# A change to a kernel

A Trainium2 kernel in raw Bass. Each change is traced through the code before it is run; then its result is given, and at the end why.

## The inputs

From the reference program:

~~~python
D_MODEL = 1024
BATCH = 1
SEQ = 2048
DEPTH = 1
DEC_BATCH = 8
DEC_SEQ = 8
PAST_LEN = 16384
PAGE_SIZE = 128
N_MIXERS = 2
SSM_WIDTH = D_MODEL // 2
SSM_GROUP = 16
SSM_GROUPS = SSM_WIDTH // SSM_GROUP
SSM_STATE = 64
SGU_WIDTH = D_MODEL
SGU_HEADS = 8
SGU_HEAD_DIM = SGU_WIDTH // SGU_HEADS
CHUNK = 128
N_EXPERT_GROUPS = 4
EXPERTS_PER_GROUP = 4
N_EXPERTS = N_EXPERT_GROUPS * EXPERTS_PER_GROUP
TOP_K = 2
D_EXPERT = D_MODEL // 4
EPS = 1e-6
kernel_name = "hybrid_s5_sgu_hmoe_step"
_drawn_inputs = setup_inputs
def setup_inputs(seed: int = 0) -> dict:
    key = jax.random.key(seed)
    ks = jax.random.split(key, 32)
    f32 = jnp.float32
    n = jnp.arange(SSM_STATE, dtype=f32)
    return {
        "x_prompt": _normal(ks[0], (BATCH, SEQ, D_MODEL), 1.0),
        "x_sample": _normal(ks[1], (DEC_BATCH, DEC_SEQ, D_MODEL), 1.0),
        "state_ssm_re": _normal(ks[2], (DEC_BATCH, SSM_GROUPS, SSM_STATE), 0.1),
        "state_ssm_im": _normal(ks[3], (DEC_BATCH, SSM_GROUPS, SSM_STATE), 0.1),
        "norm_mix": 1.0 + _normal(ks[4], (DEPTH, D_MODEL), 0.05),
        "norm_ffn": 1.0 + _normal(ks[5], (DEPTH, D_MODEL), 0.05),
        "norm_final": 1.0 + _normal(ks[6], (D_MODEL,), 0.05),
        "ssm_w_in": _normal(ks[7], (D_MODEL, SSM_WIDTH), D_MODEL ** -0.5),
        "ssm_lambda_re": -0.5 + _normal(ks[8], (SSM_GROUPS, SSM_STATE), 0.01),
        "ssm_lambda_im": math.pi * n[None, :] + _normal(ks[9], (SSM_GROUPS, SSM_STATE), 0.01),
        "ssm_log_step": jax.random.uniform(ks[10], (SSM_GROUPS,), f32, math.log(1e-3), math.log(1e-1)),
        "ssm_b_re": _normal(ks[11], (SSM_GROUPS, SSM_STATE, SSM_GROUP), (2 * SSM_GROUP) ** -0.5),
        "ssm_b_im": _normal(ks[12], (SSM_GROUPS, SSM_STATE, SSM_GROUP), (2 * SSM_GROUP) ** -0.5),
        "ssm_c_re": _normal(ks[13], (SSM_GROUPS, SSM_GROUP, SSM_STATE), (2 * SSM_STATE) ** -0.5),
        "ssm_c_im": _normal(ks[14], (SSM_GROUPS, SSM_GROUP, SSM_STATE), (2 * SSM_STATE) ** -0.5),
        "ssm_d": 1.0 + _normal(ks[15], (SSM_GROUPS, SSM_GROUP), 0.1),
        "ssm_w_out": _normal(ks[16], (SSM_WIDTH, 2 * D_MODEL), SSM_WIDTH ** -0.5),
        "sgu_w_in": _normal(ks[17], (D_MODEL, 2 * SGU_WIDTH), D_MODEL ** -0.5),
        "sgu_norm_g": 1.0 + _normal(ks[18], (SGU_WIDTH,), 0.05),
        "sgu_norm_b": _normal(ks[19], (SGU_WIDTH,), 0.02),
        "sgu_w_s": _normal(ks[20], (SGU_HEADS, CHUNK, CHUNK), CHUNK ** -0.5),
        "sgu_b_s": 1.0 + _normal(ks[21], (SGU_HEADS, CHUNK), 0.1),
        "sgu_w_out": _normal(ks[22], (SGU_WIDTH, D_MODEL), SGU_WIDTH ** -0.5),
        "moe_router_group": _normal(ks[23], (DEPTH, D_MODEL, N_EXPERT_GROUPS), D_MODEL ** -0.5),
        "moe_router_expert": _normal(ks[24], (DEPTH, D_MODEL, N_EXPERTS), D_MODEL ** -0.5),
        "moe_w_gate": _normal(ks[25], (DEPTH, N_EXPERTS, D_MODEL, D_EXPERT), D_MODEL ** -0.5),
        "moe_w_up": _normal(ks[26], (DEPTH, N_EXPERTS, D_MODEL, D_EXPERT), D_MODEL ** -0.5),
        "moe_w_down": _normal(ks[27], (DEPTH, N_EXPERTS, D_EXPERT, D_MODEL), D_EXPERT ** -0.5),
    }
def setup_inputs(seed=0):
    import zlib
    import numpy as np
    out = dict(_drawn_inputs(seed))
    spreads = {}
    factors = {}
    for name, (base, spread) in spreads.items():
        noise = np.random.default_rng([zlib.crc32(name.encode()), seed]).standard_normal(out[name].shape)
        drawn = base * np.exp(spread * noise) if base else spread * noise
        out[name] = jnp.asarray(drawn.astype(out[name].dtype))
    for name, factor in factors.items():
        out[name] = (out[name] * factor).astype(out[name].dtype)
    return out
~~~

## The kernel

This version passes the check below. Parts that the changes do not touch are left out, as marked.

~~~python
from contextlib import ExitStack
import concourse.bass as bass
from concourse import mybir
F32 = mybir.dt.float32
I32 = mybir.dt.int32
U32 = mybir.dt.uint32
F32R = mybir.dt.float32r
ALU = mybir.AluOpType
ACT = mybir.ActivationFunctionType
AX = mybir.AxisListType.X
ds = bass.ds
P = 128
D = 1024
SEQ, DECB, DECS = 2048, 8, 8
L = 8
NCH = DECB + SEQ // L
NP_CH = SEQ // L
NT = NCH * L
KD = D // P
W = 512
G, GC, ST = 32, 16, 64
PR = G // 2
CB = W // P
TT = -(-NT // P)
TF = NT // P
LAST = NT - TF * P
NG, NEG, NE = 4, 4, 16
DE = 256
SLOTS = (2 * NT + NE * (P - 1)) // P
EPS = 1e-6
INV_2PI = 0.15915494309189535
ROUND = 12582912.0
PI_HI, PI_MID, PI_LO = 6.28125, 0.0019350051879882812, 3.0199159819e-07
PI_IN = 3.1415925
RSQRT_SEED = 1597463007.0
EW = KD * 2 * DE + (DE // P) * D
CUTS, UP_CUTS = 3, 2
CW = EW // CUTS
PIECES = KD + 1
END = (4, 8, 9)
FULL = 2 * NT // P
GAP = 1024
C_EXP, C_AT, C_NEXT, C_COL = (i * SLOTS for i in range(4))
# ... lines 44 to 50 stand in the diff
NQ = 1 + NG
TA = 1 + 2 * L
HALF = NP_CH // 2
FILLS = 1 + 2 * (G // 4)
K_AT, TURN_AT, E_DVE = 11, 13, 5
RING = 8
AHEAD = 4
BIG = 65536.0
def hybrid_kernel(nc, x_rows, x_first, x_cols, s0, par, bc_in, d_in, gmix, gffn, gfin, w_in, w_out, w_route,
                  w_gu, w_dn, y_out, st_out):
    yD = nc.dram_tensor("y_by_block", (CB, P, 8, NCH), F32, kind="Internal").ap()
    x2D = nc.dram_tensor("x_mid", (NT, D), F32, kind="Internal").ap()
    sumD = nc.dram_tensor("x_sums", (NT, D), F32, kind="Internal").ap()
    tabD = nc.dram_tensor("records", (P * COLS, REC), F32, kind="Internal").ap()
    outer = ExitStack()
    with outer:
        scope = [outer]
        def sb(name, shape, dt=F32):
            return scope[0].enter_context(nc.sbuf_tensor(name, shape, dt))
        def sem(name):
            return outer.enter_context(nc.semaphore(name))
        def cut(ap, n):
            return ap[0:n]
        pbig = outer.enter_context(nc.psum_tensor("pbig", [P, 8, 512], F32))
        ident = sb("ident", [P, P])
        ones = sb("ones", [P, P])
        upper = sb("upper", [P, P])
        low = sb("low", [P, D + COLS * REC])
        gl_b = low[:, 0:D]
        tab = low[:, D:D + COLS * REC].rearrange("p (c w) -> p c w", w=REC)
        xrow = [low[:, b * D:(b + 1) * D] for b in range(2)]
        recs = sb("recs", [P, SLOTS, REC])
        rr = sb("rr", [P, TT])
        gf_p = sb("gf_p", [P, KD])
        ctrl = sb("ctrl", [1, 4 * SLOTS], I32)
        power = sb("power", [P, 1])
        gst = ExitStack()
# ... lines 88 to 148 left out
        logit = sb("logit", [P, TT, 20])
        late = sb("late", [P, 2, TT])
        eid = sb("eid", [P, 2, TT])
        place = sb("place", [P, 2, TT])
        high = sb("high", [P, 2, TT])
        tokf = sb("tokf", [P, TT])
        tokB = sb("tokB", [P, TT])
        desc = sb("desc", [P, 4])
        R1 = [sb(f"R1{i}", [P, TT]) for i in range(2)]
# ... lines 158 to 171 left out
        ssq = sb("ssq", [P, TT])
        nv = sb("nv", [P, 8])
        nvi = sb("nvi", [P, 2], I32)
        R3 = [sb(f"R3{i}", [P, TT, 4]) for i in range(2)]
        R1 += [sb(f"R1{i}", [P, TT]) for i in range(2, 4)]
        Q = [sb(f"Q{i}", [P, MOST, NQ, 4]) for i in range(3)]
        peak = [sb(f"peak{i}", [P, MOST, NQ]) for i in range(2)]
        top = [sb(f"top{i}", [P, MOST, NQ]) for i in range(2)]
        gap5 = sb("gap5", [P, MOST, NQ])
        S3 = sb("S3", [P, MOST, 3, NG])
        sel = sb("sel", [P, TT, 3])
        EX = sb("EX", [P, 2, TT, NE])
        EP = sb("EP", [P, TT, NE])
        EE = sb("EE", [P, TT, NE])
        at_rec = sb("at_rec", [P, 2, TT], U32)
        rec = sb("rec", [P, 2, TT, REC])
# ... lines 188 to 217 left out
        names = """par_in gm_in bc_in win0 win1 win2 win3 win4 win5 win6 win7 rt_in gl_in dch act_small c_g1 c_pool eps_set ld_done
# ... lines 219 to 223 left out
            dchd exp_d consts tab_set tab_clear d_ready pos_done pos_read idx_done tab_in tab_first tab_ready tot_done words_set words_done ctl_done exp_in rec_set
            gat0 gat1 gat2 gat3 xgt_done xgt_evac xgt_lo gu_done h_done sl_done ht_done ht_evac hi_split lo_split dn_done dn_evac wts0 wts1 wts2
ag0 ag1 ag2 ag3 as0 as1 as2 as3 os0 os1 os2 os3 acc_sq mean_set root_set fo_done_e ht_hi""".split()
        S = {n: sem(n) for n in names}
# ... lines 228 to 238 left out
            def go(self, ins):
                self.n += 1
                ins.then_inc(self.s, 1)
# ... lines 242 to 247 left out
        def _(sp):
# ... lines 249 to 315 left out
            def rows_of(t):
                return P if t < TF else LAST
# ... lines 318 to 330 left out
            sp.dma_start(tabD.rearrange("(p c) w -> p c w", p=P), tab[:, :, :]).then_inc(S["tab_clear"], 16)
# ... lines 332 to 336 left out
            for t in range(TT):
                c_store(t)
                if t + 2 < TT:
                    c_load(t + 2)
            sp.wait_ge(S["tab_in"], 16 * 2 * TT)
            table = tabD.rearrange("(p c) w -> p c w", p=P)
            sp.dma_start(tab[:, 0:1, :], table[:, 0:1, :]).then_inc(S["tab_first"], 16)
            sp.dma_start(tab[:, 1:COLS, :], table[:, 1:COLS, :]).then_inc(S["tab_ready"], 16)
            for q in range(2):
                sp.wait_ge(S[f"gat{q}"], 16)
# ... lines 347 to 352 left out
        def _(pool):
# ... lines 354 to 365 left out
            def cmul(ore, oim, are, aim, bre, bim, ta, tb):
                ch(pool.tensor_tensor(ta, are, bre, ALU.mult))
                ch(pool.tensor_tensor(ore, aim, bim, ALU.mult))
                ch(pool.tensor_tensor(ore, ta, ore, ALU.subtract))
# ... lines 370 to 379 left out
            for h in (slice(0, hp), slice(hp, PR)):
# ... lines 381 to 389 left out
                ch(pool.tensor_tensor(lim, ta, lim, ALU.subtract))
# ... lines 391 to 424 left out
            def b_mix(r):
# ... lines 426 to 428 left out
                pool.tensor_tensor(z[b][:, 1, :], r1[b][:, 1, :], r2[q][:, 0, :], ALU.subtract).then_inc(S["z_done"], 1)
            def b_states(r):
# ... lines 431 to 435 left out
                pool.tensor_tensor(Sp[b][:, 0, DECB + 1:NCH + 1], z[b][:, 0, :], r2[q][:, 1, :], ALU.subtract).then_inc(S["sp_done"], 1)
# ... lines 437 to 448 left out
            def c_copy(t, part):
                b, rows = t % 2, P if t < TF else LAST
# ... lines 451 to 464 left out
            pool.iota(tokf[:, :], [[P, TT]], base=0, channel_multiplier=1, allow_small_or_imprecise_dtypes=True).then_inc(S["consts"], 1)
            pool.iota(tokB[:, :], [[P, TT]], base=int(BIG), channel_multiplier=1, allow_small_or_imprecise_dtypes=True).then_inc(S["consts"], 1)
            pool.iota(slotc[:, :], [[0, 1]], base=0, channel_multiplier=1, allow_small_or_imprecise_dtypes=True).then_inc(S["consts"], 1)
            def file_rows(t, batch):
                rows = P if t < TF else LAST
                pool.wait_ge(S["idx_done"], batch + 1)
                for c in range(2):
                    pool.indirect_dma_start(tabD, bass.IndirectOffsetOnAxis(ap=at_rec[0:rows, c, t:t + 1], axis=0),
                                            rec[0:rows, c, t, :], None).then_inc(S["tab_in"], 16)
            c_copy(0, 1)
            for part in range(2):
                c_copy(1, part)
            ch(pool.memset(tab[:, :, :], 0.0))
            pool.iota(tab[:, :, SUM_AT:OUT_AT + 1].bitcast(U32), [[0, COLS], [0, 2]], base=int(BIG), channel_multiplier=0).then_inc(S["tab_set"], 1)
            for t in range(2, 15):
                for part in range(2):
                    c_copy(t, part)
            pool.wait_ge(S["tab_clear"], 16)
            for t in range(0, 4):
                file_rows(t, 0)
            for part in range(2):
                c_copy(15, part)
            for t in range(4, 7):
                file_rows(t, 0)
            for part in range(2):
                c_copy(16, part)
            for n, (lo, hi) in enumerate(BATCHES[1:]):
                for t in range(lo, hi):
                    file_rows(t, n + 1)
            pool.wait_ge(S["rl_evac"], TT)
            pool.wait_ge(S["st_stored"], 16)
            pool.wait_ge(S["dchc"], NC * TT)
            for b in range(2):
                pool.wait_ge(S[f"x2_st{b}"], 32 * (TF // 2 + 1 - b))
            pool.wait_ge(S["tab_first"], 16)
            recs_u = recs[:, :, :].bitcast(U32)
            def fetch(t):
                if t == 1:
                    pool.wait_ge(S["tab_ready"], 16)
                    pool.wait_ge(S["ctl_done"], 1)
                col = pool.value_load(ctrl[0:1, C_COL + t:C_COL + t + 1], min_val=0, max_val=REC * (COLS - 1)) if t else 0
                pool.tensor_copy(recs[:, t, :], tab[:, :, :].rearrange("p c w -> p (c w)")[:, ds(col, REC)]).then_inc(S["rec_set"], 1)
# ... lines 507 to 520 stand in the diff
                pool.indirect_dma_start(xg[t % RING][:, :], None, sumD,
                                        bass.IndirectOffsetOnAxis(ap=recs_u[:, t, OUT_AT:OUT_AT + 1], axis=0),
                                        bounds_check=NT - 1, oob_is_err=False).then_inc(S[f"ag{t % 4}"], 16)
            def sum_scatter(t):
                pool.wait_ge(S["dn_evac"], t + 1)
                pool.indirect_dma_start(sumD, bass.IndirectOffsetOnAxis(ap=recs_u[:, t, SUM_AT:SUM_AT + 1], axis=0), xg[t % RING][:, :], None,
                                        bounds_check=NT - 1, oob_is_err=False).then_inc(S[f"as{t % 4}"], 16)
            def root(t):
                pool.wait_ge(S["acc_sq"], t + 1)
                if t >= 2:
                    pool.wait_ge(S["fo_done_e"], t - 1)
                b = t % 2
                pool.tensor_scalar(emean[:, b:b + 1], ess[:, b:b + 1], 1.0 / D, EPS, ALU.mult, ALU.add).then_inc(S["mean_set"], 1)
                pool.wait_ge(S["mean_set"], t + 1)
                pool.tensor_tensor(eroot[:, b:b + 1], emean[:, b:b + 1], power[:, :], ALU.pow).then_inc(S["root_set"], 1)
            def out_scatter(t):
                pool.wait_ge(S["fo_done_e"], t + 1)
                pool.indirect_dma_start(y_out, bass.IndirectOffsetOnAxis(ap=recs_u[:, t, OUT_AT:OUT_AT + 1], axis=0), fo[t % 4][:, :], None,
                                        bounds_check=NT - 1, oob_is_err=False).then_inc(S[f"os{t % 4}"], 16)
            def step(s):
                if s >= 4:
                    sum_gather(s)
                if s >= 2:
                    sum_scatter(s - 2)
                if s >= 3:
                    out_scatter(s - 3)
                gather(s + AHEAD)
                if s >= 2:
                    root(s - 2)
            def drain(s, n):
                for k in range(s, n + 3):
                    if k < n:
                        sum_gather(k)
                    if k - 2 < n - 4:
                        sum_scatter(k - 2)
                    if k == n + 1:
                        root(k - 2)
# ... lines 558 to 578 left out
        def _(act):
# ... lines 580 to 583 left out
            act.activation(sm[:, 4, :], sm[:, 1, :], ACT.Exp, scale=float(L)).then_inc(S["act_small"], 1)
# ... lines 585 to 656 left out
            def c_y_hi(t, part):
                b, rows = t % 2, P if t < TF else LAST
# ... lines 659 to 676 left out
            def c_gate(t):
                rows = P if t < TF else LAST
# ... lines 679 to 684 left out
            def c_square(t):
                b, rows = t % 2, P if t < TF else LAST
                act.wait_ge(S["x2_done"], t + 1)
                act.activation(sg[0:rows, :], x2[b][0:rows, :], ACT.Square, accum_out=ssq[0:rows, t:t + 1]).then_inc(S["ssq_done"], 1)
            def c_turned(t):
                rows = P if t < TF else LAST
# ... lines 691 to 696 left out
            def c_routed(t):
                rows = P if t < TF else LAST
# ... lines 699 to 702 left out
            def exps(n):
                lo, hi = BATCHES[n]
                act.wait_ge(S["exp_in"], 2 * n + 1)
                act.activation(R3[1][:, lo:hi, :], R3[0][:, lo:hi, :], ACT.Exp).then_inc(S["exp_d"], 1)
                act.wait_ge(S["exp_in"], 2 * n + 2)
                act.activation(R1[2][:, lo:hi], sel[:, lo:hi, 2], ACT.Exp).then_inc(S["exp_d"], 1)
            def cut_hi(to, c):
                if c < UP_CUTS:
                    for k in range(4 * c, 4 * c + 4):
                        act.activation(WH[:, ds(to + k * 2 * DE, 2 * DE)], WR[:, k * 2 * DE:(k + 1) * 2 * DE], ACT.Copy,
                                       scale=gf_p[:, k:k + 1]).then_inc(S["hi_split"], 1)
                else:
                    act.activation(WH[:, ds(to + c * CW, CW)], WR[:, c * CW:(c + 1) * CW], ACT.Copy).then_inc(S["hi_split"], 1)
            c_y_hi(0, 1)
            for part in range(2):
                c_y_hi(1, part)
            for t in range(TT):
                c_gate(t)
                if t >= 1:
                    c_turned(t - 1)
                if t - 1 in ROUTE_A:
                    exps(ROUTE_A.index(t - 1))
                if t >= 1:
                    c_routed(t - 1)
                c_square(t)
                if t + 2 < TT:
                    for part in range(2):
                        c_y_hi(t + 2, part)
                if 4 <= t < 4 + CUTS:
                    act.wait_ge(S[f"wts{t - 4}"], 16)
                    cut_hi(EW, t - 4)
            c_turned(TF)
            c_routed(TF)
            exps(3)
            act.wait_ge(S["ctl_done"], 1)
            def e_x(s, b):
                if not early(s):
                    act.wait_ge(S["gu_done"], s - 1)
                for n in range(2):
                    act.wait_ge(S["xgt_done"], 2 * s + n + 1)
                    act.activation(xgH[b][:, 4 * n:4 * n + 4, :], pbig[:, 4 + n, :].rearrange("p (a m) -> p a m", a=4), ACT.Copy).then_inc(S["xgt_evac"], 1)
            def e_silu(s, b):
                act.wait_ge(S["gu_done"], s + 1)
                if not early(s, 1):
                    act.wait_ge(S["h_done"], s)
                act.activation(sl[:, :], pbig[:, 6, 0:DE], ACT.Silu, scale=recs[:, s, ROOT:ROOT + 1]).then_inc(S["sl_done"], 1)
            def e_ht_hi(s, b):
                act.wait_ge(S["ht_done"], s + 1)
                if not early(s):
                    act.wait_ge(S["dn_done"], s)
                act.activation(hTH[b][:, :, :], pbig[:, 7, 0:2 * P].rearrange("p (a m) -> p a m", a=2), ACT.Copy).then_inc(S["ht_hi"], 1)
            def e_square(s, b, r):
                act.wait_ge(S["dn_evac"], s + 1)
                if not early(s, 1):
                    act.wait_ge(S["acc_sq"], s)
                if not early(s):
                    act.wait_ge(S["root_set"], s - 1)
                act.activation(pbig[:, 2:4, :], xg[r][:, :].rearrange("p (a m) -> p a m", a=2), ACT.Square,
                               accum_out=ess[:, b:b + 1]).then_inc(S["acc_sq"], 1)
            def e_words(s):
                return (act.value_load(ctrl[0:1, ds(C_NEXT + s, 1)], min_val=0, max_val=EW),
                        act.value_load(ctrl[0:1, ds(C_EXP + s, 1)], min_val=0, max_val=NE - 1))
            def e_cut(s, to, e, cs):
                with act.If(to != SKIP):
                    for c in cs:
                        act.wait_ge(S[f"wts{c}"], e * 16 + 32)
                        if not early(s, 1):
                            act.wait_ge(S["gu_done"] if c < UP_CUTS else S["dn_done"], s if c < UP_CUTS else s + 1)
                        act.wait_ge(S["ctl_done"], 1)
                        cut_hi(to, c)
            def e_act(s, r, before):
                b, now = r % 2, e_words(s)
                e_silu(s, b)
                e_x(s + 1, 1 - b)
                if not early(s):
                    e_square(s - 2, b, (r - 2) % RING)
                e_ht_hi(s, b)
                if before is not None:
                    e_cut(s - 1, *before, (2,))
                e_cut(s, *now, (0, 1))
                return now
            def e_last(s, before):
                b = s % 2
                e_square(s - 2, b, (s - 2) % RING)
# ... lines 787 to 790 left out
            def e_rest(s, before):
# ... lines 792 to 796 left out
                else:
# ... lines 798 to 806 left out
                    act.nop()
# ... lines 808 to 813 left out
        def _(pe):
# ... lines 815 to 925 left out
            def c_proj(t, ns, ks=range(CB)):
                b, rows = t % 2, P if t < TF else LAST
                for n in ns:
                    if n == 2 or t == 0:
                        pe.wait_ge(S["ys_lo"], 2 * t + 1)
                    if t == 0:
                        pe.wait_ge(S["w2_lo"], (2, 3, 0, 1).index(n) + 1)
                    else:
                        pe.wait_ge(S["sig_done" if n >= 2 else "x2_done"], 2 * t - 3 + n if n >= 2 else t)
                    for k in ks:
                        if k == CB - 1:
                            pe.wait_ge(S["ys_lo"], 2 * t + 2)
                        pe.matmul(pbig[0:rows, n, :], ysH[b][:, k, 0:rows], w2H[n][:, k, :], start=(k == 0), stop=False)
                        pe.matmul(pbig[0:rows, n, :], ysH[b][:, k, 0:rows], w2L[n][:, k, :], start=False, stop=False)
                        mm = pe.matmul(pbig[0:rows, n, :], ysL[b][:, k, 0:rows], w2H[n][:, k, :], start=False, stop=(k == CB - 1))
                    if k == CB - 1:
                        mm.then_inc(S["a_done"], 1)
            def c_turn(t):
                b, rows = t % 2, P if t < TF else LAST
                pe.wait_ge(S["x2_done"], t + 1)
                for n in range(2):
                    if t >= 1:
                        pe.wait_ge(S["xt_evac"], 2 * t - 1 + n)
                    for k in range(4):
                        mm = pe.transpose(pbig[:, 4 + n, k * P:k * P + rows], x2[b][0:rows, (4 * n + k) * P:(4 * n + k + 1) * P],
                                          ident[0:rows, 0:rows])
                    mm.then_inc(S["xt_done"], 1)
            def c_logit(t):
                rows = P if t < TF else LAST
                pe.wait_ge(S["xt_evac"], 2 * t + 2)
                if t >= 1:
                    pe.wait_ge(S["rl_evac"], t)
                for k in range(KD):
                    mm = pe.matmul(pbig[0:rows, 6, 0:20], xnT[:, k, 0:rows], wr_sb[:, k, :], start=(k == 0), stop=(k == KD - 1))
                mm.then_inc(S["rl_done"], 1)
            def positions(n):
                lo, hi = BATCHES[n]
                pe.wait_ge(S["d_ready"], n + 1)
                if n >= 1:
                    pe.wait_ge(S["pos_read"], n)
                out = pbig[:, 7, 0:(hi - lo) * NE]
                pe.matmul(out, upper[:, :], EE[:, lo:hi, :].rearrange("p t e -> p (t e)"), start=True, stop=False)
                pe.matmul(out, ones[:, :], EP[:, lo:hi, :].rearrange("p t e -> p (t e)"), start=False, stop=True).then_inc(S["pos_done"], 1)
            for t in range(TT):
                if t == 0:
                    c_proj(0, (2, 3, 0, 1), range(CB - 1))
                    c_proj(0, (2, 3, 0, 1), (CB - 1,))
# ... lines 973 to 992 stand in the diff
            pe.matmul(pbig[:, 0, 0:NE], ones[:, :], EE[:, TF, :], start=True, stop=False)
            pe.matmul(pbig[:, 0, 0:NE], ones[:, :], EP[:, TF, :], start=False, stop=True).then_inc(S["tot_done"], 1)
            pe.wait_ge(S["words_set"], 1)
            for c in range(4):
                mm = pe.matmul(pbig[0:1, 1, c * SLOTS:(c + 1) * SLOTS], words_f[:, c:c + 1], ident[:, 0:SLOTS], start=True, stop=True)
            mm.then_inc(S["words_done"], 1)
            pe.wait_ge(S["ctl_done"], 1)
            pe.nop().then_inc(S["dn_done"], 1)
            def e_turn(s, r):
                pe.wait_ge(S[f"gat{r % 4}"], 4 * (s - r % 4) + 16)
                for n in range(2):
                    if not early(s, 1):
                        pe.wait_ge(S["xgt_evac"], 2 * s - 1 + n)
                        pe.wait_ge(S["xgt_lo"], 2 * s - 1 + n)
                    for k in range(4):
                        mm = pe.transpose(pbig[:, 4 + n, k * P:(k + 1) * P], xg[r][:, (4 * n + k) * P:(4 * n + k + 1) * P], ident[:, :])
                    mm.then_inc(S["xgt_done"], 1)
            def e_up(s, b, off, e):
                pe.wait_ge(S["xgt_evac"], 2 * s + 2)
                if not early(s, 1):
                    pe.wait_ge(S["h_done"], s)
                pe.wait_ge(S["lo_split"], e * PIECES + KD)
                pe.wait_ge(S["ctl_done"], 1)
                for k in range(KD):
                    w = ds(off + k * 2 * DE, 2 * DE)
                    pe.matmul(pbig[:, 6, :], xgH[b][:, k, :], WH[:, w], start=(k == 0), stop=False)
                    pe.matmul(pbig[:, 6, :], xgH[b][:, k, :], WL[:, w], start=False, stop=False)
                pe.wait_ge(S["xgt_lo"], 2 * s + 2)
                for k in range(KD):
                    mm = pe.matmul(pbig[:, 6, :], xgL[b][:, k, :], WH[:, ds(off + k * 2 * DE, 2 * DE)], start=False, stop=(k == KD - 1))
                mm.then_inc(S["gu_done"], 1)
            def e_hturn(s, b):
                pe.wait_ge(S["h_done"], s + 1)
                if not early(s, 1):
                    pe.wait_ge(S["ht_evac"], s)
                for k in range(2):
# ... lines 1029 to 1060 left out
            def e_rest(s, before):
# ... lines 1062 to 1066 left out
                else:
# ... lines 1068 to 1073 left out
                    pe.nop()
# ... lines 1075 to 1080 left out
        def _(dve):
            ch = Chain(dve, S["dch"])
            tt, ts, stt = dve.tensor_tensor, dve.tensor_scalar, dve.scalar_tensor_tensor
# ... lines 1084 to 1090 left out
            for l in range(9):
                n = ts(AN[:, 0, l, :], ang, float(L << (l - 1)) if l else 1.0, None, ALU.mult)
            ch(n)
            n_ = rh
            ch(ts(n_, x_, INV_2PI, ROUND, ALU.mult, ALU.add))
            ch(ts(n_, n_, ROUND, None, ALU.subtract))
# ... lines 1097 to 1099 left out
            ch(ts(r_, r_, PI_IN, -PI_IN, ALU.min, ALU.max))
            ts(rh, r_, 0.5, None, ALU.mult).then_inc(S["c_g1"], 1)
            def w1_lo(k):
                dve.wait_ge(S["w1_hi"], k + 1)
                stt(w1L[:, k, :], w1[:, k, :], gm_sb[:, k:k + 1], w1H[:, k, :].bitcast(F32), ALU.mult, ALU.subtract).then_inc(S["w1_lo"], 1)
            def x_lo(t):
                b, rows = t % 2, a_rows(t)
                dve.wait_ge(S["xh_done"], t + 1)
                tt(xL[b][:, :, 0:rows], xT[b][:, :, 0:rows], xH[b][:, :, 0:rows].bitcast(F32), ALU.subtract).then_inc(S["xl_done"], 1)
            def x_scale(t):
# ... lines 1110 to 1120 left out
                ts(us[0:rows, :, j, :], pbig[0:rows, t % 3, :].rearrange("p (g c) -> p g c", c=GC), rin[0:rows, t:t + 1], None, ALU.mult).then_inc(S["us_done"], 1)
# ... lines 1122 to 1126 left out
            def cmul(ore, oim, are, aim, bre, bim, tmp):
# ... lines 1128 to 1132 left out
                ch.go(tt(ore, ta, tb, ALU.subtract))
# ... lines 1134 to 1139 left out
            ch(ts(x_, x_, -2.0, 1.0, ALU.mult, ALU.add))
# ... lines 1141 to 1146 left out
            def powers():
# ... lines 1148 to 1157 left out
                ch.go(ts(PW[:, 2, :, :], PW[:, 1, :, :], -1.0, None, ALU.mult))
            def inputs_turned():
# ... lines 1160 to 1162 left out
                ch.go(ts(nr, PW[:, 0, 1, :], -1.0, None, ALU.add))
# ... lines 1164 to 1172 left out
                ch(tt(ci, q[0], q[1], ALU.subtract))
# ... lines 1174 to 1196 left out
            def turn_table(part):
# ... lines 1198 to 1202 left out
                if part == 0:
# ... lines 1204 to 1206 left out
                    ch(tt(ore, wt_tmp, ore, ALU.subtract))
# ... lines 1208 to 1261 left out
            def c_y_lo(t, part):
                b, rows = t % 2, P if t < TF else LAST
                dve.wait_ge(S["ys_hi"], 2 * t + part + 1)
                k = slice(0, CB - 1) if part == 0 else slice(CB - 1, CB)
                tt(ysL[b][:, k, 0:rows], ys[b][:, k, 0:rows], ysH[b][:, k, 0:rows].bitcast(F32), ALU.subtract).then_inc(S["ys_lo"], 1)
            def w2_lo(n):
                m = (2, 3, 0, 1).index(n)
                dve.wait_ge(S["w2_hi"], m + 1)
                tt(w2L[n][:, :, :], w2[:, :, n * 512:(n + 1) * 512], w2H[n][:, :, :].bitcast(F32), ALU.subtract).then_inc(S["w2_lo"], 1)
# ... lines 1271 to 1278 left out
            for k in range(KD):
                ts(wr_sb[:, k, :], wr_sb[:, k, :], gf_p[:, k:k + 1], None, ALU.mult).then_inc(S["wr_scaled"], 1)
            dve.memset(rr[:, :], 0.0).then_inc(S["rr_zero"], 1)
            dve.wait_ge(S["rr_zero"], 1)
            def c_mix(t):
                b, rows = t % 2, P if t < TF else LAST
# ... lines 1285 to 1297 left out
                lk(tt(x2[b][0:rows, :], x2[b][0:rows, :], xr[b][0:rows, :], ALU.add))
                dve.nop().then_inc(S["x2_done"], 1)
                dve.wait_ge(S["ssq_done"], t + 1)
                mean, y_, h_, t2 = nv[0:rows, 0:1], nv[0:rows, 1:2], nv[0:rows, 2:3], nv[0:rows, 3:4]
                lk(ts(mean, ssq[0:rows, t:t + 1], 1.0 / D, EPS, ALU.mult, ALU.add))
                lk(ts(nvi[0:rows, 0:1], mean.bitcast(I32), 1, None, ALU.logical_shift_right))
                lk(ts(nvi[0:rows, 1:2], nvi[0:rows, 0:1], -1.0, RSQRT_SEED, ALU.mult, ALU.add))
                lk(ts(h_, mean, -0.5, None, ALU.mult))
                yy = nvi[0:rows, 1:2].bitcast(F32)
                for k in range(3):
                    lk(stt(t2, yy, h_, yy, ALU.mult, ALU.mult))
                    lk(stt(y_ if k < 2 else rr[0:rows, t:t + 1], t2, 1.5, yy, ALU.add, ALU.mult))
                    yy = y_
            dch = Chain(dve, S["dchd"])
            dve.wait_ge(S["consts"], 4)
            dch(dve.memset(logit[LAST:P, TF, :], 0.0))
            dch(dve.memset(EP[:, 0, :], 0.0))
            dch(dve.memset(te[:, 0, :], 1.0))
            dch(dve.tensor_copy(rec[:, :, :, TOKEN].bitcast(U32), tokf[:, :].unsqueeze(1).to_broadcast([P, 2, TT])))
            def route_a(n):
                lo, hi = BATCHES[n]
                T_, B_, m = slice(lo, hi), slice(0, hi - lo), hi - lo
                q4 = [P, m, NQ, 4]
                dve.wait_ge(S["rl_evac"], hi)
                def b4(ap):
                    return ap.unsqueeze(3).to_broadcast(q4)
                def first_max(oh, src, mx, best):
                    dch(dve.tensor_reduce(mx, src, AX, ALU.max))
                    dch(tt(oh, src, b4(mx), ALU.is_equal))
                    dch(tt(oh, oh, desc[:, :].unsqueeze(1).unsqueeze(1).to_broadcast(q4), ALU.mult))
                    dch(dve.tensor_reduce(best, oh, AX, ALU.max))
                    dch(tt(oh, oh, b4(best), ALU.is_equal))
                five = logit[:, T_, :].rearrange("p t (q e) -> p t q e", q=NQ)
                oh1, oh2, rest = (Q[i][:, B_, :, :] for i in range(3))
                (mx1, mx2), (top1, top2) = (v[:, B_, :] for v in peak), (v[:, B_, :] for v in top)
                ohg = Q[0][:, B_, 0, :]
                first_max(oh1, five, mx1, top1)
# ... lines 1335 to 1347 stand in the diff
                            oh[:, B_, 1:NQ, :].rearrange("p t g e -> p t e g"),
                            ohg.unsqueeze(2).to_broadcast([P, m, NEG, NG]), ALU.mult))
                if hi == TT:
                    dch(dve.memset(EX[LAST:P, :, TF, :], 0.0))
                dch(tt(EE[:, T_, :], EX[:, 0, T_, :], EX[:, 1, T_, :], ALU.add))
# ... lines 1353 to 1358 stand in the diff
                two = [P, 2, m, NE]
                picked = EX[:, :, T_, :]
                rec_u = rec[:, :, T_, :].bitcast(U32)
                rank = sel[:, T_, 0:2].rearrange("p t c -> p c t")
                def both(ap):
                    return ap.unsqueeze(1).to_broadcast([P, 2, m])
                base = R1[0][:, T_]
                dch.go(tt(late[:, 0, T_], sel[:, T_, 0], sel[:, T_, 1], ALU.is_lt))
                dch.go(tt(late[:, 1, T_], sel[:, T_, 1], sel[:, T_, 0], ALU.is_lt))
                dch(dve.tensor_copy(rec[:, :, T_, ROOT], both(rr[:, T_])))
                dch.go(stt(eid[:, :, T_], rank, -float(NG * TT), both(base), ALU.mult, ALU.add))
                dch.go(stt(rec_u[:, :, :, SUM_AT], late[:, :, T_], BIG, both(tokf[:, T_]), ALU.mult, ALU.add))
                dch.go(stt(rec_u[:, :, :, OUT_AT], late[:, :, T_], -BIG, both(tokB[:, T_]), ALU.mult, ALU.add))
                dve.wait_ge(S["exp_d"], 2 * n + 2)
                gw, w1_, e21 = R1[1][:, T_], R1[3][:, T_], R1[2][:, T_]
                dch.go(ts(w1_, e21, 1.0, None, ALU.add))
                dch(dve.tensor_reduce(gw, R3[1][:, T_, :], AX, ALU.add))
                dch(tt(gw, gw, w1_, ALU.mult))
                dch(dve.reciprocal(rec[:, 0, T_, CW_], gw))
                dch.go(tt(rec[:, 1, T_, CW_], rec[:, 0, T_, CW_], e21, ALU.mult))
                dve.wait_ge(S["pos_done"], n + 1)
                dch(tt(picked, picked, pbig[:, 7, 0:m * NE].rearrange("p (t e) -> p t e", e=NE).unsqueeze(1).to_broadcast(two), ALU.mult))
                dve.nop().then_inc(S["pos_read"], 1)
                at, hi_ = place[:, :, T_], high[:, :, T_]
                dch(dve.tensor_reduce(at, picked, AX, ALU.add))
                dch(ts(hi_, at, 1.0 / P, -0.49609375, ALU.mult, ALU.add))
                dch.go(stt(at, at, float(COLS), eid[:, :, T_], ALU.mult, ALU.add))
                dch(ts(hi_, hi_, ROUND, -ROUND, ALU.add, ALU.add))
                dch(stt(at_rec[:, :, T_], hi_, float(1 - P * COLS), at, ALU.mult, ALU.add))
                dve.nop().then_inc(S["idx_done"], 1)
            def cut_piece(to, e, k):
                if k < KD:
                    w = ds(to + k * 2 * DE, 2 * DE)
                    dve.wait_ge(S["hi_split"], e * PIECES + (k + 1))
                    stt(WL[:, w], WR[:, k * 2 * DE:(k + 1) * 2 * DE], gf_p[:, k:k + 1], WH[:, w].bitcast(F32),
                        ALU.mult, ALU.subtract).then_inc(S["lo_split"], 1)
                else:
                    w = ds(to + UP_CUTS * CW, CW)
                    dve.wait_ge(S["hi_split"], e * PIECES + PIECES)
                    tt(WL[:, w], WR[:, UP_CUTS * CW:], WH[:, w].bitcast(F32), ALU.subtract).then_inc(S["lo_split"], 1)
            def cut_lo(to, e, c):
                for k in range(4 * c, 4 * c + 4) if c < UP_CUTS else (KD,):
                    cut_piece(to, e, k)
            c_y_lo(0, 1)
            for part in range(2):
                c_y_lo(1, part)
            for t in range(TT):
                c_mix(t)
                if t + 2 < TT:
                    for part in range(2):
                        c_y_lo(t + 2, part)
                if t in ROUTE_B:
# ... lines 1411 to 1418 stand in the diff
                cut_piece(EW, 0, k)
            route_a(3)
            route_b(3)
            ne, nti, ntf, cum, mask, begs = tei[:, 0, :], tei[:, 1, :], te[:, 1, :], te[:, 2, :], te[:, 3, :], te[:, 4, :]
            e_, beg, e15, h_, u_, col, at_, nx, f_, g_ = (wv[:, k:k + 1] for k in range(10))
            ei, par_ = wvi[:, 0:1], wvi[:, 1:2]
            dve.wait_ge(S["tot_done"], 1)
            dch(ts(ne, pbig[:, 0, 0:NE], float(P - 1), None, ALU.add))
            dch(ts(nti, ne, 7, None, ALU.logical_shift_right))
            dch(ts(ntf, nti, 1.0, None, ALU.max))
            dch(dve.tensor_tensor_scan(cum, te[:, 0, :], ntf, 0.0, ALU.mult, ALU.add))
            dch(ts(mask, cum, slotc[:, 0:1], None, ALU.is_le))
            dch.go(dve.tensor_reduce(e_, mask, AX, ALU.add))
            dch(tt(begs, mask, ntf, ALU.mult))
            dch.go(dve.tensor_reduce(beg, begs, AX, ALU.add))
            dch.go(ts(u_, mask[:, NE - 1:NE], -1.0, 1.0, ALU.mult, ALU.add))
            dch(ts(e15, e_, float(NE - 1), None, ALU.min))
            dch.go(tt(h_, slotc[:, :], beg, ALU.subtract))
            dch.go(dve.tensor_copy(words_f[:, 0:1], e15))
            dch(dve.tensor_copy(ei, e15))
            dch.go(ts(par_, ei, 1, None, ALU.bitwise_and))
            dch.go(stt(col, e15, float(TT), h_, ALU.mult, ALU.add))
            dch(ts(f_, h_, 0.0, None, ALU.is_equal))
            dch.go(ts(g_, e15, float(NE - 1), None, ALU.is_lt))
            dch.go(tt(col, col, u_, ALU.mult))
            dch.go(ts(at_, par_, -float(EW), float(EW - SKIP), ALU.mult, ALU.add))
            dch(ts(nx, par_, float(EW), -float(SKIP), ALU.mult, ALU.add))
            dch.go(ts(words_f[:, 3:4], col, float(REC), None, ALU.mult))
            dch.go(tt(at_, at_, u_, ALU.mult))
            dch.go(tt(nx, nx, f_, ALU.mult))
            dch(tt(g_, g_, u_, ALU.mult))
            dch.go(ts(words_f[:, 1:2], at_, float(SKIP), None, ALU.add))
            dch(tt(nx, nx, g_, ALU.mult))
            dch(ts(words_f[:, 2:3], nx, float(SKIP), None, ALU.add))
            dve.nop().then_inc(S["words_set"], 1)
            dve.wait_ge(S["words_done"], 1)
            dch(dve.tensor_copy(ctrl[:, :], pbig[0:1, 1, 0:4 * SLOTS]))
            dve.nop().then_inc(S["ctl_done"], 1)
            dve.wait_ge(S["st_stored"], 16)
            dve.wait_ge(S["rl_evac"], TT)
            def e_x_lo(s, b):
                for n in range(2):
# ... lines 1461 to 1463 left out
                    tt(xgL[b][:, 4 * n:4 * n + 4, :], pbig[:, 4 + n, :].rearrange("p (a m) -> p a m", a=4),
                       xgH[b][:, 4 * n:4 * n + 4, :].bitcast(F32), ALU.subtract).then_inc(S["xgt_lo"], 1)
# ... lines 1466 to 1470 left out
            def e_ht(s, b):
# ... lines 1472 to 1475 left out
                tt(hTL[b][:, :, :], ht, hTH[b][:, :, :].bitcast(F32), ALU.subtract).then_inc(S["ht_evac"], 1)
# ... lines 1477 to 1524 left out
            def e_rest(s, before):
# ... lines 1526 to 1530 left out
                else:
# ... lines 1532 to 1541 left out
                    dve.nop()
# ... lines 1543 to 1546 left out
def kernel(**inputs):
# ... lines 1548 to 1575 left out
    turn = [p % NG * NEG + p // NG for p in range(NE)]
# ... lines 1577 to 1602 left out
~~~

## The check

Each version is built for the chip and then run in the instruction-level simulator with its race detector on. The run must end, and the outputs must be finite and agree with the reference within bounds. A version can fail by a data race, a semaphore race, a deadlock, NaN or inf, wrong values, a read of memory that it has not written, or a refusal by the build. The simulator fills memory that was never written with NaN and refuses most reads of bytes that still belong to an earlier tile.

## Change 1, to the kernel above

~~~diff
--- before.py
+++ after.py
@@ -44,7 +44,7 @@
 COLS, REC = NE * TT, 5
 TOKEN, SUM_AT, OUT_AT, CW_, ROOT = range(REC)
 BATCHES = ((0, 7), (7, 12), (12, 15), (15, TT))
-ROUTE_A, POS_AT, ROUTE_B = (8, 13, 15), (10, 15), (10, 15)
+ROUTE_A, POS_AT, ROUTE_B = (8, 12, 15), (9, 13, 16), (10, 14, 16)
 SKIP = 1
 MOST = max(hi - lo for lo, hi in BATCHES)
 FIRST = 4
@@ -507,14 +507,18 @@
                 pool.wait_ge(S["rec_set"], t + 1)
             def gather(t):
                 r, q = t % RING, t % 4
-                fetch(t)
+                if t:
+                    fetch(t)
                 if t >= 4:
                     pool.wait_ge(S["xgt_done"], 2 * t - 6)
                 if t >= RING:
                     pool.wait_ge(S["fo_done_e"], t - RING + 1)
                     pool.wait_ge(S[f"as{q}"], 16 * (t // 4) - 16)
                 pool.indirect_dma_start(xg[r][:, :], None, x2D,
-                                        bass.IndirectOffsetOnAxis(ap=recs_u[:, t, TOKEN:TOKEN + 1], axis=0)).then_inc(S[f"gat{q}"], 16)
+                                        bass.IndirectOffsetOnAxis(ap=recs_u[:, t, TOKEN:TOKEN + 1] if t else tab.bitcast(U32)[:, 0, TOKEN:TOKEN + 1],
+                                                                  axis=0)).then_inc(S[f"gat{q}"], 16)
+                if t == 0:
+                    fetch(0)
             def sum_gather(t):
                 pool.wait_ge(S["xgt_done"], 2 * t + 2)
                 pool.wait_ge(S[f"as{t % 4}"], 16 * (t // 4))
@@ -973,20 +977,15 @@
                     pe.wait_ge(S["gelu_done"], G)
                     continue
                 c_proj(t, (2, 3))
-                if t in POS_AT:
-                    positions(POS_AT.index(t))
                 if t >= 1:
                     c_turn(t - 1)
-                if t < TF:
-                    c_proj(t, (0, 1))
-                else:
-                    c_proj(t, (0,))
-                    positions(2)
-                    c_proj(t, (1,))
+                c_proj(t, (0, 1))
                 if t == 1:
                     pe.wait_ge(S["wr_scaled"], KD)
                 if t >= 1:
                     c_logit(t - 1)
+                if t in POS_AT:
+                    positions(POS_AT.index(t))
             c_turn(TF)
             c_logit(TF)
             positions(3)
@@ -1335,13 +1334,6 @@
                 tt(R3[0][:, T_, :], logit[:, T_, 0:NG], peak[0][:, B_, 0:1].to_broadcast([P, m, 4]), ALU.subtract).then_inc(S["exp_in"], 1)
                 dch(stt(rest, oh1, -1e30, five, ALU.mult, ALU.add))
                 first_max(oh2, rest, mx2, top2)
-                dch.go(ts(R1[0][:, T_], top[0][:, B_, 0], -float(TT), float(TT * NG * (NEG + 1)), ALU.mult, ALU.add))
-                dch.go(tt(gap5[:, B_, :], mx2, mx1, ALU.subtract))
-                dch.go(tt(S3[:, B_, 0, :], top[0][:, B_, 1:NQ], ohg, ALU.mult))
-                dch(tt(S3[:, B_, 1, :], top[1][:, B_, 1:NQ], ohg, ALU.mult))
-                dch(tt(S3[:, B_, 2, :], gap5[:, B_, 1:NQ], ohg, ALU.mult))
-                dch(dve.tensor_reduce(sel[:, T_, :], S3[:, B_, :, :], AX, ALU.add))
-                dve.nop().then_inc(S["exp_in"], 1)
                 for c, oh in enumerate(Q[0:2]):
                     each = dch.go if c == 0 else dch
                     each(tt(EX[:, c, T_, :].rearrange("p t (e g) -> p t e g", g=NG),
@@ -1353,6 +1345,13 @@
                 for t in range(max(lo, 1), hi):
                     dch(tt(EP[:, t, :], EP[:, t - 1, :], EE[:, t - 1, :], ALU.add))
                 dve.nop().then_inc(S["d_ready"], 1)
+                dch.go(ts(R1[0][:, T_], top[0][:, B_, 0], -float(TT), float(TT * NG * (NEG + 1)), ALU.mult, ALU.add))
+                dch.go(tt(gap5[:, B_, :], mx2, mx1, ALU.subtract))
+                dch.go(tt(S3[:, B_, 0, :], top[0][:, B_, 1:NQ], ohg, ALU.mult))
+                dch(tt(S3[:, B_, 1, :], top[1][:, B_, 1:NQ], ohg, ALU.mult))
+                dch(tt(S3[:, B_, 2, :], gap5[:, B_, 1:NQ], ohg, ALU.mult))
+                dch(dve.tensor_reduce(sel[:, T_, :], S3[:, B_, :, :], AX, ALU.add))
+                dve.nop().then_inc(S["exp_in"], 1)
             def route_b(n):
                 lo, hi = BATCHES[n]
                 T_, m = slice(lo, hi), hi - lo
@@ -1411,8 +1410,6 @@
                     route_b(ROUTE_B.index(t))
                 if t in ROUTE_A:
                     route_a(ROUTE_A.index(t))
-                if t == TF - 1:
-                    route_b(2)
             dve.wait_ge(S["ys_done"], TT)
             dve.wait_ge(S["st_stored"], 16)
             for k in range(FIRST):
~~~

### Trace

1. The diff, in order.
   - Constants: `ROUTE_A` becomes (8, 12, 15), `POS_AT` (9, 13, 16), `ROUTE_B` (10, 14, 16).
   - Pool `gather`: for t = 0 the offsets come from `tab` column 0, and `fetch(0)` moves behind the indirect DMA. This touches `tab`, `recs[:, 0, :]`, `xg[0]`, `rec_set` and `gat0`.
   - PE loop: `positions(n)` moves to the end of iterations 9, 13 and 16. This touches bank 7, `d_ready`, `pos_read` and `pos_done`.
   - DVE `route_a`: the `R1[0]`, `gap5`, `S3` and `sel` block, with its second `exp_in`, moves behind `d_ready`.
   - DVE loop: `route_b(2)` at t = 15 goes and now comes from `ROUTE_B` at t = 16.

2. Sizes: NT = 264*8 = 2112, TT = 17, TF = 16, LAST = 64, COLS = 272. The batches are (0,7), (7,12), (12,15), (15,17). All new trigger values lie in `range(TT)`, so each batch index is used once: 0, 1, 2 in the loop and 3 after it.

3. Can `route_a` stall its own producer? It waits `rl_evac >= hi`.
   - Batch 0 at t = 8 needs 7; batch 1 at t = 12 needs 12; batch 2 at t = 15 needs 15.
   - ACT iteration 12 runs `c_gate(12)`, `c_turned(11)`, `c_routed(11)`, `c_square(12)`. DVE `c_mix(12)` already waits `ssq_done >= 13`, which comes after `c_routed(11)`. The bodies of `c_routed` are left out, but its once-per-tile counting matches `c_logit`'s `rl_evac >= t`.
   - Batch 2 at 15 is alike: `c_square(15)` follows `c_routed(14)`. No cycle arises.

4. Can PE block at `positions`?
   - positions(0), end of PE iteration 9, waits `d_ready >= 1`. That comes from `route_a(0)` in DVE iteration 8, which itself needs `rl_evac >= 7`.
   - positions(1), iteration 13, needs `d_ready` 2 (DVE 12) and `pos_read` 1 (DVE 10). route_b(0) there needs `exp_d >= 2` from ACT iteration 9 and `pos_done` 1 from PE 9.
   - positions(2), iteration 16, needs `d_ready` 3 (DVE 15) and `pos_read` 2 (DVE 14). route_b(1) needs `pos_done` 2 (PE 13) and `exp_d` 4 (ACT 13).
   - route_b(2) at DVE 16 needs `pos_done` 3, at the end of PE 16. That iteration needs `c_logit(15)`, hence `xt_evac` 32 from `c_turned(15)` in ACT 16, which precedes exps(2). All exist by then.
   - positions(3) needs `pos_read` 3 from DVE 16. The chain is acyclic.

5. Can ACT block in exps? exps(0), (1), (2) run at ACT 9, 13, 16, between `c_turned` and `c_routed`. They wait `exp_in` 2, 4, 6, issued at the ends of DVE 8, 12, 15. None of these DVE iterations needs the later ACT instruction. The two increments of a batch stay ordered because `dch` waits on later DVE work before the closing nop, so no increment is ambiguous.

6. Does the moved DVE block read overwritten data? Between its old and new places only `EX`, `EE` and `EP` are written. `ohg` is `Q[0][:, B_, 0, :]`, which the EX loop only reads; `top`, `peak`, `mx1` and `mx2` are untouched. The block's first reader follows `dch` on `first_max(oh2, ...)`. `sel` is complete through its `dch` before the second `exp_in` and before route_b. The `d_ready` nop still follows a waited `dch`. Clean.

7. Bank 7: each `positions` waits `pos_read` n, whose nop follows the waited multiply that reads the bank. Bank 0 is rewritten for `tot_done` after positions(3), whose `d_ready >= 4` lies behind `c_mix(16)` on DVE. Both conflicts are closed by these lines.

8. Pool: `file_rows(0..3, 0)` waits `idx_done` 1, still from DVE 10. Batches 1 and 2 are filed after `c_copy(16)`, so their indices at 14 and 16 feed nothing that DVE 14 to 16 needs from Pool.

9. The new offset operand: `tab` is an fp32 view of `low`, and a same-size bitcast to U32 gives [P, 1] at column 0, word TOKEN. Who writes it? SP loads `tab[:, 0:1, :]` and raises `tab_first`; Pool waits 16 before any gather. The other load covers columns 1 onwards, disjoint. The old fetch(0) used col = 0, so the tokens are the same.

10. Who relied on fetch(0) standing before gather(0)? ACT reads the record: `act.activation(sl..., ACT.Silu, scale=recs[:, s, ROOT:ROOT + 1])` in `e_silu`. Its waits are `gu_done >= s + 1` and, when not early, `h_done`. It has no `rec_set` wait; the only printed `rec_set` wait is on Pool in `fetch`.
    - Before: Pool copied `recs[:, 0, :]`, waited `rec_set` 1, and issued gather(0). Then `gat0` 16 led to e_turn(0), `xgt_done`, `xgt_evac`, e_up(0) and `gu_done` 1, so the copy came before the read.
    - After: gather(0) is issued first. `gat0` says that the rows landed, nothing about a Pool copy issued behind the DMA.

11. Is another path from Pool into `gu_done` 1 present? e_up(0) waits `xgt_evac` 2, `lo_split` 8, `ctl_done` 1 and `xgt_lo` 2. `lo_split` comes from DVE on expert 0 pieces, whose high halves ACT cuts at t = 4 to 6. `ctl_done` is DVE. Neither passes through fetch(0). Gather(1) does follow fetch(0), so an e_turn(1) placed before e_up(0) would close the gap through `gat1`. The PE main order is left out. ACT's printed `e_act` runs `e_silu(s)` before `e_x(s + 1)`, which fits PE doing e_up(s) before e_turn(s + 1); then `gat1` is not behind `gu_done` 1.

12. For t = 1 and above `fetch(t)` still precedes its gather, so only slot 0 is exposed. In time the copy is likely far ahead of the Silu, so values and NaN are not the expected sign; a race detector judges the missing order.

13. The routing reshuffle closes on every count. The forecast is an unordered Pool write and ACT read of `recs[:, 0, ROOT]`, possible rather than certain because the PE order is not printed. If it passes, that read is the riskiest access, closed by e_turn(1)'s wait on `gat1`.

Verdict before the run: it fails with a data race (chance of passing: 37 in 100).

### Result

The version failed with a data race.

~~~text
RaceCondition: Single-core race (core 0)
READ(recs) without proper synchronization with prior op WRITE(recs) which is Pool instruction #280, but this READ is only synchronized with Pool instructions through #258.
Prior Instruction I-978 :  PL TensorCopy out=[dt.float32@recs_set:[[240, 128], [1, 5]]] in=[dt.float32@low_set+1024:[[2384, 128], [1, 5]]]  update:S[rec_set]++1
Current Instruction I-5102 : ACT Activation wait:S[gu_done]>=1 out=[dt.float32@sl_set:[[256, 128], [1, 256]]] in=[dt.float32@pbig_set+3072:[[4096, 128], [1, 256]], 0, dt.float32@recs_set+4:[[240, 128], [1, 1]], 0] func=ActivationFunctionType.Silu  update:S[sl_done]++1
~~~

## Trying a fix

Step 10 found it: I-978, the Pool copy in `fetch(0)`, raises `rec_set`, and I-5102, the Silu, waits only `gu_done>=1`. Its order stops at Pool #258, before copy #280. ACT, and likely DVE's left-out readers, need `rec_set` 1; one wait each supplies it and keeps the early gather.

~~~diff
--- before.py
+++ after.py
@@ -740,4 +740,5 @@
             exps(3)
             act.wait_ge(S["ctl_done"], 1)
+            act.wait_ge(S["rec_set"], 1)
             def e_x(s, b):
                 if not early(s):
@@ -1454,4 +1455,5 @@
             dve.wait_ge(S["st_stored"], 16)
             dve.wait_ge(S["rl_evac"], TT)
+            dve.wait_ge(S["rec_set"], 1)
             def e_x_lo(s, b):
                 for n in range(2):
~~~

Both waits stand before the expert phase, so every `recs[:, 0, :]` read follows the copy. `fetch(0)` needs routing and stores already issued, nothing from ACT or DVE behind the waits, so no cycle forms. Later `rec_set` increments follow Pool's own wait on the first, so the count is safe. Slots from 1 on stay covered by their gathers. The remaining risk is a second fault in left-out lines that the race hid. Chance of passing: 88 in 100.

The patched version passed the check.

The pass confirms that `rec_set` at 1 supplies the missing order, with the early gather and the routing moves kept; the patched version was not run on a chip. It adds more order than needed: both engines wait before their expert work, so ACT's `e_x(0)` is held too, where a wait in `e_silu` would cover the reported read. The DVE hunk guesses at left-out readers, and no run tested it alone.

## Why change 1 failed

The rule that decides the case: a read on another engine needs a semaphore path from the completion of the write, and a DMA's count proves nothing about a copy issued behind that DMA. It is the race detector's rule. Before the change, `fetch(0)` and its closing wait stood before gather(0), so `gat0` carried the copy's completion on to ACT.

The Trainium skill's architecture page calls unsynchronised access to the same memory by parallel engines a real hazard, so the order is missing on a chip too. The copy follows directly on Pool, while the Silu waits for a gather, transposes and matmuls, so a stale read looks unlikely; not run.

The trace in hindsight. The forecast was right, and by the right cause. Step 10 decided it: it named the moved `fetch(0)`, the lost path through `gat0` and the exact ACT operand. Step 11 rested on left-out lines, the PE main order; the message settles that doubt, since ACT's order with Pool ends short of the copy. The patched version keeps the moved positions and routing blocks, so its pass supports the closures in steps 3 to 8.

To carry over. When a copy is moved behind a DMA that used to follow it, list every other engine's read of the copied bytes and check whether its waits descend from the copy's own increment or only from that DMA's completion.
